# A change to a kernel

A Trainium2 kernel in Tile. Each change is traced through the code before it is run; then its result is given, and at the end why.

## The inputs

From the reference program:

~~~python
D_MODEL = 2048
BATCH = 1
SEQ = 512
DEPTH = 1
D_HGRN = D_MODEL // 2
HGRN_HEAD_DIM = 128
HGRN_HEADS = D_HGRN // HGRN_HEAD_DIM
D_POOL = D_MODEL - D_HGRN
POOL_WINDOWS = (2, 4, 8, 16)
POOL_GROUPS = len(POOL_WINDOWS)
POOL_GROUP_DIM = D_POOL // POOL_GROUPS
D_MIX = D_HGRN + D_POOL
D_IN = 4 * D_HGRN + D_POOL
D_FF = ((8 * D_MODEL // 3 + 255) // 256) * 256
CONV_WIDTH = 3
CHUNK = 64
N_MOD = 6
EPS = 1e-6
kernel_name = 'hymba_style_hgrn2_pool_hybrid'
_drawn_inputs = setup_inputs
def setup_inputs(seed: int = 0):
    key = jax.random.key(seed)
    ks = jax.random.split(key, 17)
    f32 = jnp.float32
    def nrm(k, shape, scale):
        return jax.random.normal(k, shape, f32) * scale
    def gain(k, shape):
        return 1.0 + 0.02 * jax.random.normal(k, shape, f32)
    return {
        'x': nrm(ks[0], (BATCH, SEQ, D_MODEL), 1.0),
        'c': nrm(ks[1], (BATCH, D_MODEL), 1.0),
        'ada_w': nrm(ks[2], (DEPTH, D_MODEL, N_MOD * D_MODEL), 0.5 * D_MODEL ** -0.5),
        'ada_b': nrm(ks[3], (DEPTH, N_MOD * D_MODEL), 0.01),
        'mix_norm_g': gain(ks[4], (DEPTH, D_MODEL)),
        'w_in': nrm(ks[5], (DEPTH, D_MODEL, D_IN), D_MODEL ** -0.5),
        'hgrn_lower_bounds': nrm(ks[6], (DEPTH, D_HGRN), 0.1),
        'hgrn_norm_g': gain(ks[7], (DEPTH, HGRN_HEAD_DIM)),
        'pool_w': nrm(ks[8], (DEPTH, POOL_GROUPS, POOL_GROUP_DIM, POOL_GROUP_DIM), POOL_GROUP_DIM ** -0.5),
        'pool_scale': gain(ks[9], (DEPTH, D_POOL)),
        'w_out': nrm(ks[10], (DEPTH, D_MIX, D_MODEL), D_MIX ** -0.5),
        'ffn_norm_g': gain(ks[11], (DEPTH, D_MODEL)),
        'w_up': nrm(ks[12], (DEPTH, D_MODEL, 2 * D_FF), D_MODEL ** -0.5),
        'conv_w': nrm(ks[13], (DEPTH, CONV_WIDTH, D_FF), CONV_WIDTH ** -0.5),
        'conv_b': nrm(ks[14], (DEPTH, D_FF), 0.01),
        'w_down': nrm(ks[15], (DEPTH, D_FF, D_MODEL), D_FF ** -0.5),
        'final_norm_g': gain(ks[16], (D_MODEL,)),
    }
def setup_inputs(seed=0):
    import zlib
    import numpy as np
    out = dict(_drawn_inputs(seed))
    spreads = {}
    factors = {'ada_b': 4.686,
     'mix_norm_g': 8.0,
     'hgrn_norm_g': 28.116,
     'pool_scale': 24.282,
     'ffn_norm_g': 23.299,
     'conv_b': 64.0,
     'final_norm_g': 8.374}
    for name, (base, spread) in spreads.items():
        noise = np.random.default_rng([zlib.crc32(name.encode()), seed]).standard_normal(out[name].shape)
        drawn = base * np.exp(spread * noise) if base else spread * noise
        out[name] = jnp.asarray(drawn.astype(out[name].dtype))
    for name, factor in factors.items():
        out[name] = (out[name] * factor).astype(out[name].dtype)
    return out
~~~

## The kernel

This version passes the check below. Parts that the changes do not touch are left out, as marked.

~~~python
from contextlib import ExitStack
from functools import partial
import concourse.bass as bass
import concourse.tile as tile
from concourse import mybir
from concourse._compat import with_exitstack
F32 = mybir.dt.float32
F32R = mybir.dt.float32r
U8 = mybir.dt.uint8
AF = mybir.ActivationFunctionType
ALU = mybir.AluOpType
P = 128
T = 512
KT = 16
NH = 8
NCH = T // P
NJ = 44
NP0 = 3
SD = (7, 7, 6)
JD = (4,)
NSP = sum(SD)
NDS = 16 * sum(JD[:-1]) // 8
EPS = 1e-6
LEVELS = (1, 2, 4, 8, 16, 32, 64)
MASKED = (1, 2, 4, 8, 16)
U = 1024
BORD = list(range(16))
PLU = ((16, 16), (19, 19), (16, 16), (16, 48), (16, 16), (13, 13), (16, 16))
C_G1, C_AB, C_G2, C_FG = 0, 16, 112, 128
C_LB, C_NG, C_PS, C_CW, C_CB = 144, 152, 153, 161, 293
C_ID, C_IC, C_N = 337, 465, 481
@with_exitstack
def trunk_kernel(ctx: ExitStack, tc: tile.TileContext, x, c, ada, w_in, w_qft, pool_w, w_out, w_up, w_ds, w_dn, cst, msk, out):
    nc = tc.nc
    V, A, G, E = nc.vector, nc.scalar, nc.gpsimd, nc.tensor
    cp = ctx.enter_context(tc.tile_pool(name="cp", bufs=1))
    sp = ctx.enter_context(tc.tile_pool(name="sp", bufs=1))
    tp = ctx.enter_context(tc.tile_pool(name="tp", bufs=73))
    rp = ctx.enter_context(tc.tile_pool(name="rp", bufs=9))
    wp = ctx.enter_context(tc.tile_pool(name="wp", bufs=3))
    dp = ctx.enter_context(tc.tile_pool(name="dp", bufs=2, space=bass.MemoryType.DRAM))
    pm = ctx.enter_context(tc.tile_pool(name="pm", bufs=4, space=bass.MemoryType.PSUM))
    ph = ctx.enter_context(tc.tile_pool(name="ph", bufs=4, space=bass.MemoryType.PSUM))
    def tt(dt=F32, n=T):
        return tp.tile([P, T], dt, tag="t", name="t")[:, :n]
    def th():
        return sp.tile([P, 256], F32, tag="th", bufs=6, name="th")
    def mm_ps():
        return pm.tile([P, T], F32, tag="mm", name="mm")
    def sm_ps():
        return ph.tile([P, T], F32, tag="sm", name="sm")
    cs = cp.tile([P, C_N], F32, name="cs")
    mk = cp.tile([P, len(MASKED) * 256], U8, name="mk")
    ident = cs[:, C_ID:C_ID + P]
    eps = cp.tile([P, 1], F32, name="eps")
    V.memset(eps, EPS)
    ones_m = cp.tile([P, P], F32, name="ones_m")
    V.memset(ones_m, 1.0 / (P * KT))
    ones_h = cp.tile([P, P], F32, name="ones_h")
    V.memset(ones_h, 1.0 / (P * P))
    ca = [rp.tile([P, U], F32, tag="raw", name="ca") for _ in range(2)]
    for i in range(2):
        nc.sync.dma_start(ca[i], c[:, i * U:(i + 1) * U].partition_broadcast(P))
    for i in range(2):
        A.activation(ca[i], ca[i], AF.Silu)
    lbt = cp.tile([P, NH], F32, name="lbt")
    oml = cp.tile([P, NH], F32, name="oml")
    lp = cp.tile([P, NH], F32, name="lp")
    lr = cp.tile([P, NH], F32, name="lr")
    lraw = cs[:, C_LB:C_LB + NH]
    def exp_ln_table():
        tc.keep_in_program_order(A.preload_act_table_set("natural_log_exp_and_others"))
    exp_ln_table()
    mods = [cp.tile([P, KT], F32, name=f"mod{i}") for i in range(6)]
    def gemv_load(src):
        rs = [rp.tile([P, U], F32, tag="raw", name="raw") for _ in range(2)]
        for i, r in enumerate(rs):
            nc.sync.dma_start(r, src[:, i * U:(i + 1) * U])
        return rs
    def gemv(src, vec, rs=None):
        a = sp.tile([P, 2], F32, tag="acc", bufs=4, name="acc")
        for i, r in enumerate(rs or gemv_load(src)):
            V.scalar_tensor_tensor(out=r, in0=r, scalar=1.0, in1=vec[i], op0=ALU.mult, op1=ALU.mult,
                                   accum_out=a[:, i:i + 1])
        return a
    def ada_tile(m, k, rows=None):
        a = gemv(ada[m * KT + k], ca, rows and rows.pop(k))
        if (m, k) == (1, 0):
            nc.sync.dma_start(cs, cst)
        b = cs[:, C_AB + m * KT + k:C_AB + m * KT + k + 1]
        V.scalar_tensor_tensor(out=mods[m][:, k:k + 1], in0=a[:, 0:1], scalar=a[:, 1:2], in1=b,
                               op0=ALU.add, op1=ALU.add)
    def split_weights(r, n, place=(0, 0)):
        w = wp.tile([P, 2 * U + P], F32R, tag="w", name="w")
        a, b = place
        b += 64 * (b < a)
        h, l = w[:, a:a + n], w[:, U + b:U + b + n]
        A.copy(h, r)
        V.tensor_tensor(l, r, h.bitcast(F32), op=ALU.subtract)
        return h, l
    class Stream:
        def __init__(self, aps, ahead, prep):
            self.aps, self.ahead, self.prep = aps, ahead, prep
            self.raw, self.hl, self.nr, self.np, self.i = {}, {}, 0, 0, -1
        def load(self, upto):
            while self.nr < len(self.aps) and self.nr <= upto:
                r = rp.tile([P, U], F32, tag="raw", name="raw")
                nc.sync.dma_start(r, self.aps[self.nr])
                self.raw[self.nr] = r
                self.nr += 1
        def get(self):
            self.i += 1
            n = (self.i + self.prep) // 2
            self.load(n + self.ahead)
            while self.np < len(self.aps) and self.np <= n:
                self.hl[self.np] = split_weights(self.raw.pop(self.np), U)
                self.np += 1
            u, half = divmod(self.i, 2)
            h, l = self.hl[u] if half == 0 else self.hl.pop(u)
            sl = slice(half * T, (half + 1) * T)
            return h[:, sl], l[:, sl]
    def mm3(o, wH, wL, mH, mL, start, stop):
        E.matmul(o, wH, mH, start=start, stop=False)
        E.matmul(o, wH, mL, start=False, stop=False)
        E.matmul(o, wL, mH, start=False, stop=stop)
    def rstd_of(ps, n=T):
        r = tt(n=n)
        A.activation(r, ps, AF.Ln, bias=eps)
        A.activation(r, r, AF.Exp, scale=-0.5)
        return r
    def hl_tiles():
        return (tp.tile([P, T], F32R, tag="t", name="hh"), tp.tile([P, T], F32R, tag="t", name="hl"))
    def split_scaled(src, sc):
        h, l = hl_tiles()
        A.activation(h, src, AF.Copy, scale=sc)
        V.scalar_tensor_tensor(out=l, in0=src, scalar=sc, in1=h.bitcast(F32), op0=ALU.mult, op1=ALU.subtract)
        return h, l
    def split_shifted(src, sh):
        h, l = hl_tiles()
        A.activation(h, src, AF.Identity, bias=sh)
        V.scalar_tensor_tensor(out=l, in0=src, scalar=sh, in1=h.bitcast(F32), op0=ALU.add, op1=ALU.subtract)
        return h, l
    def split(src, pool=False):
        h, l = hl_tiles()
        A.copy(h, src)
        (G if pool else V).tensor_tensor(l, src, h.bitcast(F32), op=ALU.subtract)
        return h, l
    def sumsq(ssa, k, t, eng):
        if k == 0:
            A.activation(ssa, t, AF.Square)
        else:
            s = tt(n=t.shape[-1])
            A.activation(s, t, AF.Square)
            eng.tensor_tensor(ssa, ssa, s, op=ALU.add)
    units = [w_in[i] for i in range(80)] + [w_out[2 * f + i] for i in range(2) for f in range(KT)]
    units += [w_up[j, q] for j in range(NP0) for q in range(4)]
    st = Stream(units, ahead=0, prep=2)
    accs = [mm_ps() for _ in range(4)] + [sm_ps() for _ in range(4)]
    xs, hs = [], []
    ssa = tt()
    a1 = cp.tile([P, KT], F32, name="a1")
    for k in range(KT):
        ada_tile(1, k)
        xt = tt()
        nc.sync.dma_start(xt, x[k])
        V.scalar_tensor_tensor(out=a1[:, k:k + 1], in0=mods[1][:, k:k + 1], scalar=1.0, in1=cs[:, C_G1 + k:C_G1 + k + 1],
                               op0=ALU.add, op1=ALU.mult)
        sumsq(ssa, k, xt, V)
        xs.append(xt)
        hs.append(split_scaled(xt, a1[:, k:k + 1]))
        for f in range(8):
            if f % 4 == 0:
                wH, wL = st.get()
            sl = slice((f % 4) * P, (f % 4 + 1) * P)
            mm3(accs[f], wH[:, sl], wL[:, sl], hs[k][0], hs[k][1], k == 0, k == KT - 1)
    st.ahead, st.prep = 1, 3
    mf = tt(n=len(MASKED) * 64)
    nc.sync.dma_start(mf, msk)
    for i in range(len(MASKED)):
        G.tensor_copy(mk[:, i * 256:(i + 1) * 256].rearrange("p (n c) -> p n c", n=NCH),
                      mf[:, i * 64:(i + 1) * 64].unsqueeze(1).broadcast_to([P, NCH, 64]))
    V.tensor_tensor(lp, lraw, lraw, op=ALU.subtract)
    A.activation(lp, lp, AF.Exp)
    V.reciprocal(lr, lp)
    V.tensor_tensor(lp, lp, lr, op=ALU.mult)
    V.tensor_tensor(lbt, lp, lp, op=ALU.subtract)
    V.tensor_scalar(lbt, lbt, 0.0, 1.0, ALU.max, ALU.min)
# ... lines 188 to 205 left out
    biases = cp.tile([P, KT + 2 * NP0], F32, name="biases")
    ngs = cp.tile([P, 1], F32, name="ngs")
    V.tensor_scalar(ngs, cs[:, C_NG:C_NG + 1], float(P) ** -0.5, None, ALU.mult)
    def log_sig(z):
        a = tt()
        A.activation(a, z, AF.Abs)
        A.activation(a, a, AF.Exp, scale=-1.0)
        A.activation(a, a, AF.Ln, bias=1.0)
        V.scalar_tensor_tensor(out=a, in0=z, scalar=0.0, in1=a, op0=ALU.min, op1=ALU.subtract)
        return a
    def silu_batch(items):
        for z, b in items:
            tc.keep_in_program_order(A.activation(z, z, AF.Silu, bias=b))
        exp_ln_table()
    def bias_col(f):
        b = BORD.index(f)
        return biases[:, b:b + 1]
    def biased(f):
        z = raw_z.pop(f)
        if f < KT:
            V.tensor_scalar(z, z, bias_col(f), None, ALU.add)
        return z
    def zi(hd, f):
        return 2 * hd + f + (hd >= 4) * 8
    def have(hd, f):
        i = zi(hd, f)
        return nbias[0] > BORD.index(i) if i < KT else i in raw_z
    def fin_q(hd):
        if hd % 2 == 0:
            items = []
            for i in range(2):
                f = zi(hd + i, 0)
                qs[hd + i] = raw_z.pop(f)
                items.append((qs[hd + i], bias_col(f) if f < KT else 0.0))
            silu_batch(items)
        A.activation(qs[hd], qs[hd], AF.Copy, scale=oml[:, hd:hd + 1])
    def fin_f(hd):
        z = biased(zi(hd, 1))
        m = log_sig(z)
        r = tt()
        V.tensor_tensor(r, m, z, op=ALU.subtract)
        kk = tt()
        A.activation(kk, r, AF.Exp)
        A.activation(z, z, AF.Exp, scale=-1.0)
        A.activation(z, z, AF.Ln, scale=lbt[:, hd:hd + 1], bias=1.0)
        V.tensor_tensor(m, m, z, op=ALU.add)
        ks[hd], lfs[hd], rs[hd] = kk, m, r
    def chunks(t):
        return t.rearrange("p (n t) -> p n t", n=NCH)
    def hgrn(hd):
# ... lines 256 to 263 left out
        X = {}
        sls = [slice(n * P, (n + 1) * P) for n in range(NCH)]
        def vw(t, h):
            return t.rearrange("p (b u h) -> p b u h", u=2, h=h)
        def cw(t, h):
            return t[:, :256].rearrange("p (b h) -> p b h", h=h)
        def diag_pe():
            X["d"] = d = sm_ps()
            for sl in sls:
                E.matmul(d[:, sl], kk[:, sl], q[:, sl], start=True, stop=True)
        def diag_cp():
            X["sc"] = sc = tt()
            V.tensor_tensor(chunks(sc), chunks(X.pop("d")), ident.unsqueeze(1).broadcast_to([P, NCH, P]), op=ALU.mult)
# ... lines 277 to 280 left out
            def ends(u):
                return cv[:, :, u, h - 1:h].broadcast_to([P, nb, h])
# ... lines 283 to 307 left out
        def lev_cp(li):
            h = LEVELS[li]
            s, sc = X.pop(("s", li)), X["sc"]
            if h in MASKED:
                V.copy_predicated(vw(sc, h)[:, :, 1, :], cw(mk[:, li * 256:(li + 1) * 256], h), cw(s, h))
            else:
                w = 2 * h
                for b in range(P // w):
                    src = s[b * w:b * w + h, :256].rearrange("p (n b h) -> p n b h", n=NCH, h=h)[:, :, b, :]
                    A.copy(chunks(sc[b * w:b * w + h])[:, :, b * w + h:b * w + w], src)
        def fin_vec():
            ce = chunks(c_)
            X["el"] = el = sp.tile([P, NCH], F32, tag="el", bufs=4, name="el")
            A.activation(el, ce[:, :, P - 1], AF.Exp)
            X["kd"] = r_
            A.activation(r_, r_, AF.Exp)
            A.activation(c_, c_, AF.Exp)
            V.tensor_tensor(q, q, c_, op=ALU.mult)
        def kt_pe():
            kd = X.pop("kd")
            X["kp"] = kp = sm_ps()
            for n in range(NCH - 1):
                E.transpose(kp[:, sls[n]], kd[:, sls[n]], ident)
        def kt_cp():
            X["kT"] = kT = tt()
            A.copy(kT[:, :3 * P], X.pop("kp")[:, :3 * P])
        def s_pe():
            kT, v = X.pop("kT"), vs[hd // 4]
            X["dS"] = dS = sm_ps()
            for n in range(NCH - 1):
                E.matmul(dS[:, sls[n]], kT[:, sls[n]], v[n][:, f0:f0 + P], start=True, stop=True)
        def s_cp():
            dS, el = X.pop("dS"), X.pop("el")
            X["S"] = S = tt()
            A.copy(S[:, sls[0]], dS[:, sls[0]])
            for n in range(1, NCH - 1):
                V.scalar_tensor_tensor(out=S[:, sls[n]], in0=S[:, sls[n - 1]], scalar=el[:, n:n + 1], in1=dS[:, sls[n]],
                                       op0=ALU.mult, op1=ALU.add)
        def o_pe():
            S, sc, v = X.pop("S"), X.pop("sc"), vs[hd // 4]
            X["o"] = o = sm_ps()
            for n in range(NCH):
                E.matmul(o[:, sls[n]], v[n][:, f0:f0 + P], sc[:, sls[n]], start=True, stop=n == 0)
                if n:
                    E.matmul(o[:, sls[n]], S[:, sls[n - 1]], q[:, sls[n]], start=False, stop=True)
        def o_cp():
            o = X.pop("o")
            X["sq"] = sq = tt()
            A.activation(sq, o, AF.Square)
            X["y"] = y = tt()
            A.activation(y, o, AF.Copy, scale=ngs)
        def n_pe():
            X["n"] = nrm = sm_ps()
            E.matmul(nrm, ones_h, X.pop("sq"), start=True, stop=True)
        def n_cp():
            y = X.pop("y")
            V.tensor_tensor(y, y, rstd_of(X.pop("n")), op=ALU.mult)
            ys[hd] = y
        def nop():
            pass
# ... lines 368 to 383 left out
    def fin_u(ui):
# ... lines 385 to 397 left out
        hd_ = sp.tile([P, 16], F32, tag="uh", bufs=2, name="uh")
        V.tensor_tensor(hd_[:, :w - 1], p[:, :w - 1], cs[:, C_IC:C_IC + w - 1], op=ALU.mult)
        V.scalar_tensor_tensor(out=p, in0=p, scalar=1.0 / w, in1=b, op0=ALU.mult, op1=ALU.subtract)
# ... lines 401 to 403 left out
        V.tensor_tensor(l, p, h.bitcast(F32), op=ALU.subtract)
        pooled[ui] = (h, l)
        yield
    POOLW = (2, 4, 8, 16)
    def pool_all():
        for gi in range(4):
# ... lines 410 to 413 left out
            r = rp.tile([P, U], F32, tag="raw", name="raw")
# ... lines 415 to 436 left out
    def pump(n=1):
        for _ in range(n):
            i = 0
            while i < len(bg):
                r = next(bg[i], None)
                if r is None:
                    bg.pop(i)
                elif r:
                    i += 1
                else:
                    break
    pq = []
    def pump_pool():
        while pq:
            try:
                next(pq[0])
                break
            except StopIteration:
                pq.pop(0)
    def bcast_vec(m):
        ps = sm_ps()
        E.transpose(ps[:KT, :P], m, ident)
        row = sp.tile([KT, P], F32, tag="row", bufs=2, name="row")
        A.copy(row, ps[:KT, :P])
        d = dp.tile([KT, P], F32, tag="dv", name="dv")
# ... lines 462 to 464 left out
        for i in range(2):
            r = rp.tile([P, U], F32, tag="raw", name="sb")
# ... lines 467 to 469 left out
    def bias_all():
        sb = bcast_vec(mods[0])
        yield
        for f in range(KT):
            a = gemv(w_qft[f], sb)
            V.tensor_tensor(biases[:, f:f + 1], a[:, 0:1], a[:, 1:2], op=ALU.add)
            nbias[0] += 1
            yield
    def std_tile(srcs, o, side=None):
        n = len(srcs)
        for k in range(n):
            if k % 4 == 0:
                wH, wL = st.get()
            sl = slice((k % 4) * P, (k % 4 + 1) * P)
            mm3(o, wH[:, sl], wL[:, sl], srcs[k][0], srcs[k][1], k == 0, k == n - 1)
            if side is not None and k % 4 == 3:
                side()
    adaq = [(0, k) for k in range(KT)]
    def mk_side(pumps=0.0, adas=0.0, bgs=0.0, pools=0.0):
        acc = [0.0, 0.0, 0.0, 0.0]
        def f():
            for i, (r, fn) in enumerate(((pumps, pump), (adas, ada_next), (bgs, lambda: next(bgen, None)), (pools, pump_pool))):
                acc[i] += r
                while acc[i] >= 1:
                    acc[i] -= 1
                    fn()
        return f
    def ada_next():
        if adaq:
            ada_tile(*adaq.pop(0))
    def x_scale():
        for k in range(KT):
            V.scalar_tensor_tensor(out=xs[k], in0=xs[k], scalar=a1[:, k:k + 1], in1=rb0, op0=ALU.mult, op1=ALU.mult)
            yield
# ... lines 504 to 506 left out
    def resplit1():
        for k in range(len(hs_new), len(hs_new) + 4):
            hs_new.append(split_shifted(xs[k], mods[0][:, k:k + 1]))
# ... lines 510 to 516 left out
        V.tensor_tensor(z, o, rb0, op=ALU.mult)
# ... lines 518 to 523 left out
    def proj_i(g, side):
# ... lines 525 to 535 left out
        for n in range(NCH):
            t = tt()
            A.copy(t, o[n])
            vs[g].append(t)
    bg += [hgrn(hd) for hd in range(4)]
    proj_i(0, mk_side(pumps=0.5, bgs=0.4))
    pq += [pool_all()]
    sd = mk_side(pumps=0.75, adas=0.25, bgs=0.32, pools=0.5)
    for f in range(8, 16):
        o = mm_ps()
        std_tile(hs, o, side=sd)
        z = tt()
        A.copy(z, o)
        raw_z[f + 8] = z
        if f % 2:
            bg.append(hgrn(f // 2))
    proj_i(1, mk_side(pumps=0.75, adas=0.5, pools=0.5))
    for _ in bgen:
# ... lines 554 to 556 left out
    for hd in range(8):
        o = mm_ps()
        std_tile(hs, o, side=sd)
        t = tt()
        A.copy(t, o)
        gs.append(t)
    while pq:
        pump_pool()
    x1 = []
    hs = [split(ys.pop(k)) for k in range(NH, 2 * NH)]
    sd = mk_side(pumps=1, adas=0.5)
    def gate_silu():
        silu_batch([(t, 0.0) for t in gs])
    def gate_y():
        for hd in range(8):
            if hd in ys and gs[hd] is not None:
                V.tensor_tensor(ys[hd], ys[hd], gs[hd], op=ALU.mult)
                gs[hd] = None
    for f in range(KT):
        xr = tt()
        nc.sync.dma_start(xr, x[f])
        o = mm_ps()
        std_tile(hs, o, side=sd)
        V.scalar_tensor_tensor(out=xr, in0=o, scalar=mods[2][:, f:f + 1], in1=xr, op0=ALU.mult, op1=ALU.add)
        x1.append(xr)
        if f == 3:
            gate_silu()
        if f > 3:
            gate_y()
    while bg:
        pump()
        gate_y()
    hs = [split(ys.pop(k)) for k in range(NH)]
    while len(adaq) > KT:
        ada_next()
    a2 = cp.tile([P, KT], F32, name="a2")
    V.scalar_tensor_tensor(out=a2, in0=mods[4], scalar=1.0, in1=cs[:, C_G2:C_G2 + KT], op0=ALU.add, op1=ALU.mult)
    h2 = []
    def scaled(k):
        h2.append(split_scaled(x1[k], a2[:, k:k + 1]))
    sd = mk_side(adas=0.2)
    ssa = tt()
    for f in range(KT):
        o = mm_ps()
        std_tile(hs, o, side=sd)
        V.scalar_tensor_tensor(out=x1[f], in0=o, scalar=mods[2][:, f:f + 1], in1=x1[f], op0=ALU.mult, op1=ALU.add)
        sumsq(ssa, f, x1[f], V)
        if f < 8:
            scaled(f)
    for k in range(8, KT):
        scaled(k)
    def up_mm(hs, mid=None, post=None):
        oa, ov = mm_ps(), mm_ps()
        for kh in range(2):
            for o in (oa, ov):
                for k in (8 * kh, 8 * kh + 4):
                    wH, wL = st.get()
                    for i in range(4):
                        sl = slice(i * P, (i + 1) * P)
                        mm3(o, wH[:, sl], wL[:, sl], *hs[k + i], k + i == 0, k + i == KT - 1)
                    if post is not None:
                        post()
                if o is oa and kh == 0 and mid is not None:
                    mid()
        return oa, ov
    def glu(j, a, v):
        t = tt()
        w0, w1, w2 = (cs[:, C_CW + i * NJ + j:C_CW + i * NJ + j + 1] for i in range(3))
        A.activation(t, a, AF.Identity, scale=w2, bias=cs[:, C_CB + j:C_CB + j + 1])
        V.scalar_tensor_tensor(out=t[:, 1:], in0=a[:, :T - 1], scalar=w1, in1=t[:, 1:], op0=ALU.mult, op1=ALU.add)
        V.scalar_tensor_tensor(out=t[:, 2:], in0=a[:, :T - 2], scalar=w0, in1=t[:, 2:], op0=ALU.mult, op1=ALU.add)
        A.activation(t, t, AF.Silu)
        V.tensor_tensor(t, t, v, op=ALU.mult)
        return t
    P1, Q5, P2, P7, Q3, P6, Q4 = SEQ = range(7)
    BANK = {Q5: "W", Q3: "W", P1: "X", P2: "X", P7: "Z", Q4: "Z", P6: "Y"}
    class Fast:
        def __init__(self, groups):
            self.groups = groups
            self.events = {}
            self.hl, self.raw = {}, {}
            self.at = -100
            for n in range(len(groups)):
                s = 7 * n
                self.put(s - 7, partial(self.load, n, "T", 1))
                self.put(s - 7, partial(self.load, n, P1, 0))
                self.put(s - 4, partial(self.load, n, P2, 2))
                self.put(s - 3, partial(self.first, n))
                self.put(s - 2, partial(self.load, n, Q3, 3))
                self.put(s + 3, partial(self.split, n, P6, "T", False))
                self.put(s + 3, partial(self.fourth, n))
                self.put(s - 1, partial(self.split, n, Q5, "T", False))
                self.put(s - 1, partial(self.dsum, n, "T", 3))
                for i in (P1, P2, P7, Q3):
                    self.put(s + i - 2, partial(self.split, n, i, i, i != P2))
                self.put(s + 4, partial(self.split, n, Q4, "T", True))
        def put(self, step, fn):
            self.events.setdefault(step, []).append(fn)
        def load(self, n, key, q):
            r = self.new(n)
            nc.sync.dma_start(r, self.groups[n][q])
            self.raw[n, key] = r
        def new(self, n):
            return rp.tile([P, U], F32, tag="raw", name="raw")[:, :self.groups[n][0].shape[-1]]
        def first(self, n):
            r = self.new(n)
            V.tensor_tensor(r, self.raw[n, P1], self.raw[n, "T"], op=ALU.add)
            self.raw[n, P7] = self.raw[n, "T"]
            self.raw[n, "T"] = r
            self.dsum(n, P7, 3)
        def dsum(self, n, key, q):
            G.dma_start(self.raw[n, key], self.groups[n][q], accum_op=ALU.add)
        def fourth(self, n):
            t = self.raw[n, "T"]
            V.tensor_tensor(t, t, self.raw.pop((n, P2)), op=ALU.add)
        def split(self, n, i, key, drop):
            self.hl[n, i] = split_weights(self.raw[n, key], self.groups[n][0].shape[-1], PLU[i])
            if drop:
                del self.raw[n, key]
        def upto(self, step):
            for s in range(self.at + 1, step + 1):
                for fn in self.events.pop(s, ()):
                    fn()
            self.at = max(self.at, step)
    groups, off = [[w_up[j, q] for q in range(4)] for j in range(NP0, NJ)], 0
    for m in SD:
        for _ in range(8):
            groups.append([])
            for _ in range(4):
                groups[-1].append(w_ds[off:off + P * m * P].rearrange("(p n) -> p n", p=P))
                off += P * m * P
    fast = Fast(groups)
    nstep = [0]
    def product(n, i, opnd, banks):
        fast.upto(nstep[0])
        nstep[0] += 1
        wH, wL = fast.hl.pop((n, i))
        o = banks[BANK[i]][:, :256]
        first = i in (Q5, P1, P7, P6)
        for k in range(len(opnd)):
            sl = slice(k * P, (k + 1) * P)
            mH, mL = opnd[k]
            E.matmul(o, wH[:, sl], mH, start=first and k == 0, stop=False, skip_group_check=True)
            E.matmul(o, wH[:, sl], mL, start=False, stop=False, skip_group_check=True)
            E.matmul(o, wL[:, sl], mH, start=False, stop=k == len(opnd) - 1, skip_group_check=True)
    def new_banks():
        return {"X": mm_ps(), "Z": mm_ps(), "Y": sm_ps(), "W": sm_ps()}
    def split2(src):
        h, l = split(src)
        return [(h[:, i * 256:(i + 1) * 256], l[:, i * 256:(i + 1) * 256]) for i in range(2)]
    rb2, raws = [], []
    x1d = dp.tile([KT, P, T], F32, tag="x1d", name="x1d", bufs=1)
    def mid():
        ps = sm_ps()
        E.matmul(ps, ones_m, ssa, start=True, stop=True)
        rb2.append(rstd_of(ps))
    for f in range(KT):
        nc.sync.dma_start(x1d[f], x1[f])
    hop = {i: [] for i in range(7)}
    A1, A2 = [], []
    def make_a():
        for k in range(KT):
            V.scalar_tensor_tensor(out=x1[k], in0=x1[k], scalar=a2[:, k:k + 1], in1=rb2[0], op0=ALU.mult, op1=ALU.mult)
            if k % 2 == 0:
                A1.append(tt())
                A2.append(tt())
            c = slice((k % 2) * 256, (k % 2 + 1) * 256)
            A.activation(A1[-1][:, c], x1[k][:, :256], AF.Identity, bias=mods[3][:, k:k + 1])
            A.activation(A2[-1][:, c], x1[k][:, 256:], AF.Identity, bias=mods[3][:, k:k + 1])
            if k % 4 == 3:
                yield
        x1.clear()
    def make_h():
        for m in range(4):
            hop[P1] += split2(A1[m])
        yield
        S1 = []
        for m in range(4):
            t = tt()
            V.tensor_tensor(t, A2[m], A2[m + 4], op=ALU.subtract)
            S1.append(t)
            hop[Q5] += split2(t)
        yield
        for m in range(4):
            hop[P2] += split2(A1[m + 4])
        yield
        for m in range(4):
            V.tensor_tensor(A2[m], A1[m], A2[m], op=ALU.subtract)
            hop[P7] += split2(A2[m])
        yield
        for m in range(4):
            V.tensor_tensor(S1[m], A1[m], S1[m], op=ALU.subtract)
            V.tensor_tensor(A1[m + 4], A1[m + 4], S1[m], op=ALU.subtract)
            hop[Q3] += split2(A1[m + 4])
        yield
        for m in range(4):
            hop[P6] += split2(S1[m])
        yield
        for m in range(4):
            hop[Q4] += split2(A2[m + 4])
    ma, mh = make_a(), make_h()
    vec2 = []
    bload = {}
    def bias_load(i):
        if i < 2 * NP0:
            bload[i] = gemv_load(w_qft[KT + i])
    def bias2(i):
        a = gemv(None, vec2[0], bload.pop(i))
        V.tensor_tensor(biases[:, KT + i:KT + i + 1], a[:, 0:1], a[:, 1:2], op=ALU.add)
        if i == 2 * NP0 - 1:
            vec2.clear()
    ad = dp.tile([NJ - 2 * NSP, P, T], F32, tag="ad", name="ad", bufs=1)
    od = dp.tile([7, NSP, P, 256], F32, tag="od", name="od", bufs=1)
    OIX = {P2: 0, Q4: 1, Q5: 2, P7: 3, Q3: 4, P6: 5, P1: 6}
    held = {}
    def emit(j, t):
        if j >= 2 * NSP:
            nc.sync.dma_start(ad[j - 2 * NSP], t)
            return
        held[j] = t
        if j ^ 1 not in held:
            return
        p = j // 2
        a, b = held.pop(2 * p), held.pop(2 * p + 1)
        s, r = tt(), tt()
        lo, hi = slice(0, 256), slice(256, 512)
        V.tensor_tensor(s[:, lo], a[:, hi], b[:, hi], op=ALU.subtract)
        V.tensor_tensor(s[:, hi], a[:, lo], a[:, hi], op=ALU.subtract)
        V.tensor_tensor(r[:, hi], a[:, lo], s[:, lo], op=ALU.subtract)
        V.tensor_tensor(r[:, lo], b[:, lo], r[:, hi], op=ALU.subtract)
        for i, q in ((0, b), (2, s), (4, r)):
            nc.sync.dma_start(od[i:i + 2, p].rearrange("i p t -> p i t"), q.rearrange("p (i t) -> p i t", i=2))
        nc.sync.dma_start(od[6, p], a[:, lo])
    def late(jj):
        for i in (2 * jj, 2 * jj + 1):
            V.tensor_scalar(raws[i], raws[i], biases[:, KT + i:KT + i + 1], None, ALU.add)
        emit(jj, glu(jj, raws[2 * jj], raws[2 * jj + 1]))
        raws[2 * jj] = raws[2 * jj + 1] = None
    sides = [None, [lambda: next(ma, None)] * 4 + [partial(bias_load, 0), partial(bias2, 0), partial(bias_load, 1), partial(bias2, 1)],
             [partial(bias_load, 2), partial(bias2, 2), partial(bias_load, 3), partial(bias2, 3)]]
    def side2():
        q = sides[jj]
        if q:
            q.pop(0)()
        elif jj == NP0 - 1:
            next(mh, None)
    for jj in range(NP0):
        pr = up_mm(h2, mid if jj == 0 else None, side2 if jj else None)
        for o in pr:
            z = tt()
            V.tensor_tensor(z, o, rb2[0], op=ALU.mult)
            raws.append(z)
        if jj == 0:
            while adaq:
                ada_next()
            vec2.append(bcast_vec(mods[3]))
        if jj == NP0 - 2:
            fast.upto(-5)
    h2.clear()
    todo = {(1, P7): partial(late, 0), (2, P1): partial(bias_load, 4), (2, Q4): partial(bias2, 4), (3, P7): partial(late, 1),
            (4, P1): partial(bias_load, 5), (4, Q4): partial(bias2, 5), (5, P7): partial(late, 2)}
    arow = {}
    def ada_load(k):
        arow[k] = gemv_load(ada[5 * KT + k])
    for k in range(KT):
        todo[7 + 2 * k, P1] = partial(ada_load, k)
        todo[7 + 2 * k, Q4] = partial(ada_tile, 5, k, arow)
    def group(n, opnds, ready=None, done=None):
        b = new_banks()
        a, v = tt(), tt()
        u, e = th(), th()
        for i in SEQ:
            if ready is not None:
                ready(i)
            product(n, i, opnds[i], b)
            X, Y, Z, W = (b[k][:, :256] for k in "XYZW")
            if i == P1:
                A.copy(u, X)
            elif i == Q5:
                A.copy(e, W)
            elif i == P2:
                A.copy(a[:, :256], X)
            elif i == P7:
                V.tensor_tensor(e, e, Z, op=ALU.subtract)
            elif i == P6:
                V.tensor_tensor(u, u, Y, op=ALU.subtract)
                V.tensor_tensor(v[:, 256:], e, u, op=ALU.subtract)
                V.tensor_tensor(v[:, :256], W, u, op=ALU.subtract)
            elif i == Q4:
                V.tensor_tensor(a[:, 256:], Z, u, op=ALU.add)
            if done is not None:
                done(i)
            if (n, i) in todo:
                todo.pop((n, i))()
        return a, v
    def hop_ready(i):
        while len(hop[i]) < 8:
            next(mh, None)
    seq = [(f, k) for ci, n in enumerate(JD) for f in range(KT) for k in range(n)]
    class Down:
        def __init__(self):
            self.raw, self.hl, self.nl, self.ns, self.at = {}, {}, 0, 0, 0
        def load(self, upto):
            while self.nl < min(upto, w_dn.shape[0]):
                r = rp.tile([P, U], F32, tag="raw", name="raw")
                nc.sync.dma_start(r, w_dn[self.nl])
                self.raw[self.nl] = r
                self.nl += 1
        def split(self, upto):
            while self.ns < min(upto, NDS):
                self.hl[self.ns] = split_weights(self.raw.pop(self.ns), U)
                self.ns += 1
        def get(self):
            u, c = divmod(self.at, 8)
            if c == 0:
                self.load(u + 6)
                self.split(u + 3)
                self.hl.pop(u - 1, None)
            self.at += 1
            wH, wL = self.hl[u]
            return wH[:, c * P:(c + 1) * P], wL[:, c * P:(c + 1) * P]
    dn = Down()
    dact = []
    def act_pair(p):
        r = rp.tile([P, U], F32, tag="raw", name="raw")
        nc.sync.dma_start(r.rearrange("p (i t) -> p i t", i=2), ad[2 * p:2 * p + 2].rearrange("i p t -> p i t"))
        for i in range(2):
            dact.append(split(r[:, i * T:(i + 1) * T]))
    npair = [0]
    def act_more(upto):
        while npair[0] < upto:
            act_pair(npair[0])
            npair[0] += 1
    dop = []
    def operands(c, i):
        p0, m = sum(SD[:c]), SD[c]
        res = []
        for q in range(0, m, 4):
            w = min(4, m - q)
            r = rp.tile([P, U], F32, tag="raw", name="raw")
            nc.sync.dma_start(r[:, :w * 256].rearrange("p (m t) -> p m t", m=w),
                              od[OIX[i], p0 + q:p0 + q + w].rearrange("m p t -> p m t"))
            for g in range(0, w, 2):
                src = r[:, g * 256:(g + min(2, w - g)) * 256]
                if w - g > 1:
                    res += split2(src)
                else:
                    t = tp.tile([P, T], F32R, tag="t", name="hh")
                    h, l = t[:, :256], t[:, 256:]
                    A.copy(h, src)
                    V.tensor_tensor(l, src, h.bitcast(F32), op=ALU.subtract)
                    res.append((h, l))
        return res
    def handover(c, old):
        def f(i):
            old[i] = None
            if c < len(SD):
                dop[c][i] = operands(c, i)
            else:
                act_more(min(JD[0] // 2, i))
                if i >= P6:
                    if NDS:
                        dn.load(2 * (i - P6) + 2)
                        dn.split(i - P6 + 1)
                    else:
                        ws_next()
        return f
    for m in SD:
        dop.append({})
    x1 += [None] * KT
    def x1_load(f):
        if f < KT:
            x1[f] = tt()
            nc.sync.dma_start(x1[f], x1d[f])
    ws = []
    def ws_next():
        u = NDS + len(ws) // 2
        if u < w_dn.shape[0]:
            dn.load(u + 4)
            r = dn.raw.pop(u)
            ws.extend(split(r[:, i * T:(i + 1) * T]) for i in range(2))
    pend = None
    for n in range(NJ - NP0):
        r = (n + NP0,) + group(n, hop, hop_ready if n == 0 else None, handover(0, hop) if n == NJ - NP0 - 1 else None)
        if pend is not None:
            emit(pend[0], glu(*pend))
        pend = r
    emit(pend[0], glu(*pend))
    ng = NJ - NP0
    for c in range(len(SD)):
        for f in range(8):
            if c == 0:
                x1_load(f)
                x1_load(f + 8)
            a, v = group(ng, dop[c], None, handover(c + 1, dop[c]) if f == 7 else None)
            ng += 1
            for i, q in ((f + 8, v), (f, a)):
                V.scalar_tensor_tensor(out=x1[i], in0=q, scalar=mods[5][:, i:i + 1], in1=x1[i], op0=ALU.mult, op1=ALU.add)
    act_more(JD[0] // 2)
    for ci, n in enumerate(JD[:-1]):
        nxt = sum(JD[:ci + 2]) // 2
        for f in range(KT):
            o = mm_ps() if f % 2 else sm_ps()
            for k in range(n):
                wH, wL = dn.get()
                mm3(o, wH, wL, *dact[k], k == 0, k == n - 1)
            if f >= 4 and f % 2 == 0:
                act_more(min(nxt, npair[0] + 1))
            if ci == len(JD) - 2 and f >= 6 and f % 2 == 0:
                ws_next()
            V.scalar_tensor_tensor(out=x1[f], in0=o, scalar=mods[5][:, f:f + 1], in1=x1[f], op0=ALU.mult, op1=ALU.add)
        act_more(nxt)
        del dact[:n]
    exp_ln_table()
    ssa = tt()
    HT = T // 2
    n = JD[-1]
    for hf in range(2):
        c0 = slice(hf * HT, (hf + 1) * HT)
        xf = [x1[f][:, c0] for f in range(KT)]
        sl2 = []
        for f in range(KT):
            if f % 2 == 0:
                ws_next()
            wH, wL = ws[f]
            o = (mm_ps() if f % 2 else sm_ps())[:, :HT]
            for k in range(n):
                sl = slice(k * P, (k + 1) * P)
                mm3(o, wH[:, sl], wL[:, sl], dact[k][0][:, c0], dact[k][1][:, c0], k == 0, k == n - 1)
            V.scalar_tensor_tensor(out=xf[f], in0=o, scalar=mods[5][:, f:f + 1], in1=xf[f], op0=ALU.mult, op1=ALU.add)
            if f < KT - 2:
                sumsq(ssa[:, c0], f, xf[f], V)
            else:
                sl2.append(tt(n=HT))
                A.activation(sl2[-1], xf[f], AF.Square)
        for f in range(KT):
            A.activation(xf[f], xf[f], AF.Copy, scale=cs[:, C_FG + f:C_FG + f + 1])
        ps = sm_ps()[:, :HT]
        E.matmul(ps, ones_m, ssa[:, c0], start=True, stop=False)
        E.matmul(ps, ones_m, sl2[0], start=False, stop=False)
        E.matmul(ps, ones_m, sl2[1], start=False, stop=True)
        rb = rstd_of(ps, HT)
        for g in range(4):
            ob = rp.tile([P, U], F32, tag="raw", name="ob")
            for i in range(4):
                f = 4 * g + i
                (G if i == 2 else V).tensor_tensor(ob[:, i * HT:(i + 1) * HT], xf[f], rb, op=ALU.mult)
            nc.sync.dma_start(out[4 * g:4 * g + 4, :, c0].rearrange("f p t -> p f t"),
                              ob.rearrange("p (f t) -> p f t", f=4))
def _layout(inputs):
    import numpy as np
    def ac(a):
        return np.ascontiguousarray(a)
    def cols(v):
        return v.reshape(-1, P).T
    x = ac(inputs["x"][0].T).reshape(KT, P, T)
    ada = ac(inputs["ada_w"][0].T).reshape(96, P, KT * P)
    def std(w):
        k, f = w.shape
        w = w.reshape(2, k // 2 // P, P, f // P, P).transpose(3, 0, 2, 1, 4)
        return ac(w).reshape(2 * (f // P), P, U)
# ... lines 1018 to 1025 left out
    qfu = np.concatenate([qf[:, :4].reshape(2048, 8, P), u.reshape(2048, 8, P)], axis=1)[:, BORD]
    up0 = np.stack([inputs["w_up"][0][:, (h * NJ + j) * P:(h * NJ + j + 1) * P] for j in range(NP0) for h in range(2)], axis=1)
    w_qft = ac(np.concatenate([qfu, up0], axis=1).transpose(1, 2, 0))
    pool_w = ac(inputs["pool_w"][0].reshape(4, 2, P, 256).transpose(0, 2, 1, 3)).reshape(4, P, 512)
    wo = inputs["w_out"][0]
    w_out = std(np.concatenate([wo[1024:], wo[:1024]], axis=0))
    w_up = ac(inputs["w_up"][0].reshape(2, 8, P, 2, NJ, P).transpose(4, 0, 3, 2, 1, 5)).reshape(NJ, 4, P, U)
    wd = inputs["w_down"][0].reshape(NJ, P, KT, P)
    w_ds, p0 = [], 0
    for m in SD:
        w = wd[2 * p0:2 * (p0 + m)].reshape(m, 2, P, 2, 8, P).transpose(4, 1, 3, 2, 0, 5)
        w_ds.append(ac(w).reshape(-1))
        p0 += m
    w_ds = np.concatenate(w_ds)
    wd = wd[2 * NSP:]
    w_dn = np.concatenate([wd[sum(JD[:i]):sum(JD[:i + 1])].transpose(2, 0, 1, 3).reshape(-1, P, P) for i in range(len(JD))])
    w_dn = ac(w_dn.reshape(-1, 8, P, P).transpose(0, 2, 1, 3)).reshape(-1, P, U)
    cw = inputs["conv_w"][0]
    t = np.arange(16)
# ... lines 1045 to 1048 left out
        np.eye(P, dtype=np.float32), np.broadcast_to((1.0 / (t + 1)).astype(np.float32), (P, 16)),
# ... lines 1050 to 1052 left out
    for h in MASKED:
        j = np.arange(64)[None, :]
        tpos = (j // h) * 2 * h + h + j % h
        ms.append(((s // (2 * h) == tpos // (2 * h)) & (s % (2 * h) < h)).astype(np.float32))
    msk = np.concatenate(ms, axis=1)
    return [x, ac(inputs["c"]), ada, ac(w_in), w_qft, pool_w, w_out, w_up, w_ds, w_dn, ac(cst), ac(msk)]
def kernel(**inputs):
    import numpy as _np
# ... lines 1061 to 1066 left out
    for i, a in enumerate(_layout({k: _np.asarray(v) for k, v in inputs.items()})):
        arrays[f"in_{i}_dram"] = a
        args.append(nc.dram_tensor(f"in_{i}_dram", a.shape, _mybir.dt.from_np(a.dtype), kind="ExternalInput").ap())
    args.append(nc.dram_tensor("out_0_dram", (KT, P, T), F32, kind="ExternalOutput").ap())
# ... lines 1071 to 1076 left out
~~~

## The check

Each version is built for the chip and then run in the instruction-level simulator with its race detector on. The run must end, and the outputs must be finite and agree with the reference within bounds. A version can fail by a data race, a semaphore race, a deadlock, NaN or inf, wrong values, a read of memory that it has not written, or a refusal by the build. The simulator fills memory that was never written with NaN and refuses most reads of bytes that still belong to an earlier tile. Tile gives a tile its slot at its first write; tiles of one tag take their slots in the order in which the code first writes them, while other ready work may be reordered; a deadlock over slots is found when the kernel is built. The race detector takes semaphore waits and drains, with what follows from them, as order. Queue order serves between TensorE's matmuls and transposes, except in the row-tile case below; on another engine it does not order a compute instruction's write after an earlier compute instruction's read, whatever the distance. It also counts as data races, when nothing orders them, two engines on one PSUM bank and 32-partition quadrant, reads included; two matmuls from different row tiles of one tiling mode into one bank and quadrant; and two Pool instructions in which different Q7 cores both read or both write the same 16 partitions, the cores being counted from each operand's start partition. A wait on an engine's compute instruction covers its earlier compute instructions. Most reads of SBUF or PSUM bytes last written under another tensor's name are refused, padding included.

## Change 1, to the kernel above

~~~diff
--- before.py
+++ after.py
@@ -16,8 +16,9 @@
 NCH = T // P
 NJ = 44
 NP0 = 3
-SD = (7, 7, 6)
-JD = (4,)
+SD = (6, 6, 6)
+MID = (3, 3, 2)
+JD = (4, 4)
 NSP = sum(SD)
 NDS = 16 * sum(JD[:-1]) // 8
 EPS = 1e-6
@@ -83,8 +84,8 @@
             V.scalar_tensor_tensor(out=r, in0=r, scalar=1.0, in1=vec[i], op0=ALU.mult, op1=ALU.mult,
                                    accum_out=a[:, i:i + 1])
         return a
-    def ada_tile(m, k, rows=None):
-        a = gemv(ada[m * KT + k], ca, rows and rows.pop(k))
+    def ada_tile(m, k):
+        a = gemv(ada[m * KT + k], ca)
         if (m, k) == (1, 0):
             nc.sync.dma_start(cs, cst)
         b = cs[:, C_AB + m * KT + k:C_AB + m * KT + k + 1]
@@ -631,13 +632,21 @@
     P1, Q5, P2, P7, Q3, P6, Q4 = SEQ = range(7)
     BANK = {Q5: "W", Q3: "W", P1: "X", P2: "X", P7: "Z", Q4: "Z", P6: "Y"}
     class Fast:
-        def __init__(self, groups):
+        def __init__(self, groups, extra):
             self.groups = groups
             self.events = {}
             self.hl, self.raw = {}, {}
             self.at = -100
+            self.start = []
+            u = 0
             for n in range(len(groups)):
-                s = 7 * n
+                for _ in range(extra.get(n, 0)):
+                    s = 7 * n + u
+                    self.put(s - 4, partial(self.load_plain, u))
+                    self.put(s - 2, partial(self.split_plain, u))
+                    u += 1
+                s = 7 * n + u
+                self.start.append(s)
                 self.put(s - 7, partial(self.load, n, "T", 1))
                 self.put(s - 7, partial(self.load, n, P1, 0))
                 self.put(s - 4, partial(self.load, n, P2, 2))
@@ -656,6 +665,12 @@
             r = self.new(n)
             nc.sync.dma_start(r, self.groups[n][q])
             self.raw[n, key] = r
+        def load_plain(self, u):
+            r = rp.tile([P, U], F32, tag="raw", name="raw")
+            nc.sync.dma_start(r, w_dn[u])
+            self.raw["p", u] = r
+        def split_plain(self, u):
+            self.hl["p", u] = split_weights(self.raw.pop(("p", u)), U)
         def new(self, n):
             return rp.tile([P, U], F32, tag="raw", name="raw")[:, :self.groups[n][0].shape[-1]]
         def first(self, n):
@@ -685,7 +700,8 @@
             for _ in range(4):
                 groups[-1].append(w_ds[off:off + P * m * P].rearrange("(p n) -> p n", p=P))
                 off += P * m * P
-    fast = Fast(groups)
+    NU = NJ - NP0
+    fast = Fast(groups, {NU + 8 * c: m for c, m in enumerate(MID)})
     nstep = [0]
     def product(n, i, opnd, banks):
         fast.upto(nstep[0])
@@ -816,11 +832,22 @@
     todo = {(1, P7): partial(late, 0), (2, P1): partial(bias_load, 4), (2, Q4): partial(bias2, 4), (3, P7): partial(late, 1),
             (4, P1): partial(bias_load, 5), (4, Q4): partial(bias2, 5), (5, P7): partial(late, 2)}
     arow = {}
-    def ada_load(k):
-        arow[k] = gemv_load(ada[5 * KT + k])
-    for k in range(KT):
-        todo[7 + 2 * k, P1] = partial(ada_load, k)
-        todo[7 + 2 * k, Q4] = partial(ada_tile, 5, k, arow)
+    def ada_load(i):
+        arow[i] = r = rp.tile([P, U], F32, tag="raw", name="raw")
+        nc.sync.dma_start(r, ada[5 * KT + i // 2][:, i % 2 * U:(i % 2 + 1) * U])
+    def ada_half(i):
+        if i % 2 == 0:
+            arow["a"] = sp.tile([P, 2], F32, tag="acc", bufs=4, name="acc")
+        a, r, k = arow["a"], arow.pop(i), i // 2
+        V.scalar_tensor_tensor(out=r, in0=r, scalar=1.0, in1=ca[i % 2], op0=ALU.mult, op1=ALU.mult,
+                               accum_out=a[:, i % 2:i % 2 + 1])
+        if i % 2:
+            b = cs[:, C_AB + 5 * KT + k:C_AB + 5 * KT + k + 1]
+            V.scalar_tensor_tensor(out=mods[5][:, k:k + 1], in0=a[:, 0:1], scalar=a[:, 1:2], in1=b,
+                                   op0=ALU.add, op1=ALU.add)
+    for i in range(2 * KT):
+        todo[7 + i, P2] = partial(ada_load, i)
+        todo[7 + i, P6] = partial(ada_half, i)
     def group(n, opnds, ready=None, done=None):
         b = new_banks()
         a, v = tt(), tt()
@@ -876,6 +903,7 @@
             wH, wL = self.hl[u]
             return wH[:, c * P:(c + 1) * P], wL[:, c * P:(c + 1) * P]
     dn = Down()
+    dn.nl = NDS
     dact = []
     def act_pair(p):
         r = rp.tile([P, U], F32, tag="raw", name="raw")
@@ -888,42 +916,38 @@
             act_pair(npair[0])
             npair[0] += 1
     dop = []
-    def operands(c, i):
+    oraw = {}
+    def oload(c, i):
         p0, m = sum(SD[:c]), SD[c]
-        res = []
+        oraw[c, i] = []
         for q in range(0, m, 4):
             w = min(4, m - q)
             r = rp.tile([P, U], F32, tag="raw", name="raw")
             nc.sync.dma_start(r[:, :w * 256].rearrange("p (m t) -> p m t", m=w),
                               od[OIX[i], p0 + q:p0 + q + w].rearrange("m p t -> p m t"))
+            oraw[c, i].append((r, w))
+    def osplit(c, i):
+        dop[c][i] = []
+        for r, w in oraw.pop((c, i)):
             for g in range(0, w, 2):
-                src = r[:, g * 256:(g + min(2, w - g)) * 256]
-                if w - g > 1:
-                    res += split2(src)
-                else:
-                    t = tp.tile([P, T], F32R, tag="t", name="hh")
-                    h, l = t[:, :256], t[:, 256:]
-                    A.copy(h, src)
-                    V.tensor_tensor(l, src, h.bitcast(F32), op=ALU.subtract)
-                    res.append((h, l))
-        return res
-    def handover(c, old):
+                dop[c][i] += split2(r[:, g * 256:(g + 2) * 256])
+    for c, m in enumerate(MID):
+        F = fast.start[NU + 8 * c]
+        M = F - m
+        for i, t in zip(SEQ, (M - 4, M - 2, M, M + 1, M + 2, F + 1, F + 3)):
+            fast.put(t - 3, partial(oload, c, i))
+            fast.put(t, partial(osplit, c, i))
+    def release(old, c):
         def f(i):
             old[i] = None
-            if c < len(SD):
-                dop[c][i] = operands(c, i)
-            else:
-                act_more(min(JD[0] // 2, i))
+            if c == len(SD):
+                act_more(JD[0] // 2 + min(JD[1] // 2, i))
                 if i >= P6:
-                    if NDS:
-                        dn.load(2 * (i - P6) + 2)
-                        dn.split(i - P6 + 1)
-                    else:
-                        ws_next()
+                    ws_next()
         return f
     for m in SD:
         dop.append({})
-    x1 += [None] * KT
+    x1[:] = [None] * KT
     def x1_load(f):
         if f < KT:
             x1[f] = tt()
@@ -936,37 +960,42 @@
             r = dn.raw.pop(u)
             ws.extend(split(r[:, i * T:(i + 1) * T]) for i in range(2))
     pend = None
-    for n in range(NJ - NP0):
-        r = (n + NP0,) + group(n, hop, hop_ready if n == 0 else None, handover(0, hop) if n == NJ - NP0 - 1 else None)
+    for n in range(NU):
+        r = (n + NP0,) + group(n, hop, hop_ready if n == 0 else None, release(hop, 0) if n == NU - 1 else None)
         if pend is not None:
             emit(pend[0], glu(*pend))
         pend = r
     emit(pend[0], glu(*pend))
-    ng = NJ - NP0
+    act_more(JD[0] // 2)
+    ng, up = NU, 0
+    def middle(u):
+        fast.upto(nstep[0])
+        nstep[0] += 1
+        wH, wL = fast.hl.pop(("p", u))
+        for f in (2 * u, 2 * u + 1):
+            if x1[f] is None:
+                x1_load(f)
+            o = mm_ps() if f % 2 else sm_ps()
+            for k in range(JD[0]):
+                sl = slice((f % 2 * JD[0] + k) * P, (f % 2 * JD[0] + k + 1) * P)
+                mm3(o, wH[:, sl], wL[:, sl], *dact[k], k == 0, k == JD[0] - 1)
+            V.scalar_tensor_tensor(out=x1[f], in0=o, scalar=mods[5][:, f:f + 1], in1=x1[f], op0=ALU.mult, op1=ALU.add)
     for c in range(len(SD)):
+        if c == 0:
+            for f in range(2 * MID[0]):
+                x1_load(f)
+        for _ in range(MID[c]):
+            middle(up)
+            up += 1
         for f in range(8):
-            if c == 0:
-                x1_load(f)
-                x1_load(f + 8)
-            a, v = group(ng, dop[c], None, handover(c + 1, dop[c]) if f == 7 else None)
+            for i in (f, f + 8):
+                if x1[i] is None:
+                    x1_load(i)
+            a, v = group(ng, dop[c], None, release(dop[c], c + 1) if f == 7 else None)
             ng += 1
             for i, q in ((f + 8, v), (f, a)):
                 V.scalar_tensor_tensor(out=x1[i], in0=q, scalar=mods[5][:, i:i + 1], in1=x1[i], op0=ALU.mult, op1=ALU.add)
-    act_more(JD[0] // 2)
-    for ci, n in enumerate(JD[:-1]):
-        nxt = sum(JD[:ci + 2]) // 2
-        for f in range(KT):
-            o = mm_ps() if f % 2 else sm_ps()
-            for k in range(n):
-                wH, wL = dn.get()
-                mm3(o, wH, wL, *dact[k], k == 0, k == n - 1)
-            if f >= 4 and f % 2 == 0:
-                act_more(min(nxt, npair[0] + 1))
-            if ci == len(JD) - 2 and f >= 6 and f % 2 == 0:
-                ws_next()
-            V.scalar_tensor_tensor(out=x1[f], in0=o, scalar=mods[5][:, f:f + 1], in1=x1[f], op0=ALU.mult, op1=ALU.add)
-        act_more(nxt)
-        del dact[:n]
+    del dact[:JD[0]]
     exp_ln_table()
     ssa = tt()
     HT = T // 2
~~~

### Trace

**Step 1. The diff by hunk.**
- Constants: `SD = (6, 6, 6)`, `MID = (3, 3, 2)`, `JD = (4, 4)`. They give `NSP` = 18 and `NDS` = 8.
- `ada_tile` loses `rows`.
- `Fast` takes `extra`, keeps `start`, and gains `load_plain` (tag "raw") and `split_plain` (tag "w").
- `fast` is built with `{41: 3, 49: 3, 57: 2}`.
- `ada_load` and `ada_half` handle one half row each: one "raw" tile, columns of `acc`, `mods[5]`.
- `dn.nl = NDS`.
- `operands` becomes `oload` ("raw") and `osplit` ("t"), run from `fast` events. `handover` becomes `release`.
- Main loop: `act_more(2)` after the last `emit`, a new `middle` (PSUM "mm"/"sm"), with `x1_load` for f = 0..5 before it. The `Down` loop is removed, and `del dact[:4]` is added.

**Step 2. Shapes and layout.** `ad` has 44 - 36 = 8 rows and `sum(JD)` = 8. `w_dn` holds 2·16·4 = 128 blocks, so 16 units. Units 0..7 serve `JD[0]` with two f of four k each, which matches `(f % 2 * JD[0] + k) * P`. Units 8..15 serve the tail, and `ws_next` starts at u = 8. With `dn.nl = 8`, `dn.load(12)` loads 8..11 before the pop. `w_ds` pieces are P·6·P long and tiles are cut to 768 columns. For m = 6 the raws have w = 4 and w = 2, both even, so `split2` on g = 0, 2 and g = 0 stays inside them. The shapes hold.

**Step 3. Halved ada rows.** i = 0..31 run in groups 7..38. Load comes after P2 and use after P6. Column 0 of `a` is written for even i and column 1 for odd i, before `scalar=a[:, 1:2]` is read. The last use of `ca` is in group 38, and `mods[5]` is first read in `middle`. Both `ca` slots are free from then on. Closed by `todo[7 + i, P6]`.

**Step 4. Step numbers.** Units 0, 1, 2 have s = 287, 288, 289, and `start[41]` = 290. Group 40 takes steps 280..286, `middle(0..2)` take 287..289, and group 41 starts at 290. Later, `start[49]` = 349 and `start[57]` = 407. The counters `nstep` and `start` agree. Plain units load at 283, 284, 285 and split at 285, 286, 287.

**Step 5. Tag "w", 3 slots.** Every split runs two steps before its product, plain units included. At step n the tiles of n, n+1 and n+2 are live, which is three. Each slot is freed by matmuls already supplied with weights. No trouble here.

**Step 6. Tag "t", 73 slots.** `dop[c]` holds 7·6 = 42, `x1` holds 16, `dact` 8, `a` and `v` 2, which is 68. Before that `hop` holds 56. `osplit(0, P1)` comes at 283, after `hop` P1, Q5 and P2 had their last products at 280..282. The count is within 73. Only order could hurt.

**Step 7. Tag "raw", 9 slots, around group 40.** For c = 0, F = 290 and M = 287. `osplit` times are 283, 285, 287, 288, 289, 291, 293. `oload` times are 280, 282, 284, 285, 286, 288, 290. Each `oload` takes two raws.

After all events up to step 286:
- Group 41: `T` and `P1` (loaded at 283), `P2` (286). That is 3.
- `oload` P2 (284), P7 (285) and Q3 (286), none split. That is 6.
- Plain unit 2 (285), to be split at 287. That is 1.
- Group 40: Q3 was split at 282, `P2` was freed at 283 by `fourth`, and its `T` was split for Q4 at 284. Nothing is left.
- Plain 0 and 1 were split at 285 and 286.

Ten tiles stand against nine slots. Does this alone block? Not yet: `split_plain(2)` needs only a "w" slot, freed by earlier products, so other ready work may free that raw. Nine remain.

**Step 8. The next raw in code order.** After group 40 the code runs `emit(pend[0], glu(*pend))` and then `act_more(JD[0] // 2)`. That calls `act_pair(0)`: `r = rp.tile([P, U], F32, tag="raw", name="raw")`, filled by DMA. It needs a slot while these nine are held: group 41's T, P1 and P2, and three `oload` pairs.

Can group 41's go?
- `T` and `P1` are read by `first` at 287, which writes a new raw `r`. That raw is later in tag order than the `act_pair` raw. `T` and `P1` also have later splits.
- `P2` has its last read in `fourth`, step 293, which needs the same new `T`.

None of the three can be released.

Can the `oload` raws go? Their only readers are `osplit(0, P2)` at 287, P7 at 288 and Q3 at 289, all run by `fast.upto` inside `middle` or later. Each reader starts with `A.copy(h, src)` into a new tile of tag "t". In code order `act_pair` comes first: `dact.append(split(r[:, i * T:(i + 1) * T]))` writes tag "t" tiles before those. Tiles of one tag are first written in code order, so the `osplit` tiles wait for the `act_pair` tiles, although "t" slots are free. The `act_pair` tiles need `r`, which needs a raw slot.

**Step 9. The cycle.** The `act_pair(0)` raw waits for a slot. Every slot is held by a tile whose release needs either a later raw (group 41) or a later "t" tile (`osplit`). Those "t" tiles wait behind the splits of that same raw. Reordering other ready work does not help, since both tag orders are fixed.

**Step 10. Does the count rest on anything uncertain?** `ca` and `vec2` are finished by groups 38 and 4. If either still held slots, the squeeze would be tighter. The unprinted functions allocate no raw at this point. The old code loaded and split inside one `operands` call, so no unsplit operand raw stood across `act_more`. The removed block took its `act_more` after the groups.

As a cross-check on earlier counts above nine, the `bias_load` of group 2 exceeds nine in plain code order too. There the older weight tiles leave through "w" splits that need no later raw, so that place resolves itself.

**Step 11. The remaining places.** At c = 1, M = 346. No `act_more` intervenes there, and the `osplit` tiles have no predecessor waiting for raw. `release` at c = 3 brings four pairs in total, and `del dact[:4]` leaves the last four. `middle` writes [P, 512] into one bank with start at k = 0 and stop at k = 3. `x1_load` for f = 0..5 precedes `middle`, and the rest are guarded by `is None`. The `od` rows are written well before step 280, since pair 17 is emitted after group 33. No second fault appears.

**Step 12. Weighing.** The values and indices look consistent. The slot cycle at `act_more(JD[0] // 2)` holds on every schedule and would be met while the kernel is built, before any simulated value. The forecast is a deadlock over the "raw" slots, tied to the order of tag "t".

Verdict before the run: it deadlocks (chance of passing: 10 in 100).

### Result

The version deadlocked.

~~~text
DeadlockException: Deadlock detected!
Tile w_16533 (needed by I-16534, InstTensorCopy from kernel.py::99) is waiting for a slot of tag 'w' (without tag= or offset=, a tile's tag is its name) of pool 'wp' (bufs=3); all of that tag's slots are held by w_16357, w_16405, w_16485.
Tile raw_16453 (needed by I-16454, InstDMACopy from kernel.py::910) is waiting for a slot of tag 'raw' (without tag= or offset=, a tile's tag is its name) of pool 'rp' (bufs=9); all of that tag's slots are held by raw_16283, raw_16285, raw_16329, raw_16331, raw_16374, raw_16376, raw_16408, raw_16410, raw_16412.
If the tiles on a line above must be live at the same time, raise bufs= for their tag or give some of them another tag.
  line 1100, in kernel: with _tile.TileContext(nc) as tc:
~~~

## Trying a fix

Step 9 found this cycle. raw_16453 is the `act_pair(0)` tile; its nine holders are group 41's T, P1, P2 and three `oload` pairs. w_16533, group 41's P1 split, waits behind `middle`'s matmuls on `dact`. `act_more` must run before the squeeze.

~~~diff
--- before.py
+++ after.py
@@ -966,6 +966,7 @@
             emit(pend[0], glu(*pend))
         pend = r
+        if n == NU - 2:
+            act_more(JD[0] // 2)
     emit(pend[0], glu(*pend))
-    act_more(JD[0] // 2)
     ng, up = NU, 0
     def middle(u):
~~~

After group 39, step 279 has run: four "raw" tiles are live and the first `oload` comes at 280, so both pairs fit. They read `ad` rows of j = 36 to 39, emitted by then. Tag "t" holds 56 `hop` tiles, 8 of `dact` and about 5 others, within 73. Later counts of ten raws leave through `osplit` or weight splits that need no later raw. A hidden second slot cycle there is the main risk. Chance of passing: 82 in 100.

The patched version passed the check.

The pass confirms that `act_more` after group 39 breaks the cycle and that the check finds no second fault behind it; the patched version was not run on a chip. It cures the fault: both pairs take their slots earlier, and the change otherwise stays. It gives up eight "t" slots held through group 40. "`act_more` must run before the squeeze" is too strong: operand loads in another tag, if SBUF has room for it, would also break the cycle.

## Why change 1 failed

The rule that decides the case is the check's: tiles of one tag are first written in code order, and a deadlock over slots is found when the kernel is built. The slot counts come from the code. Before the change, `operands` loaded and split in one call, and `act_more` for the first pairs began in the last product group, through `handover`. So no operand pair stood unread across a load of `act_pair`.

On a chip. The build stops while the instructions are being ordered, so no program exists and nothing reaches a chip.

The trace in hindsight. Steps 7 to 9 decided it, and their counts hold on a recount.

Step 5 is false in "Each slot is freed by matmuls already supplied with weights. No trouble here." The `middle` matmuls also need `dact`, so all three "w" slots stayed held.

The message fits the early split of plain unit 2: it has nine raw holders where ten tiles were counted. That the unprinted functions take no raw here rested on left-out lines; the nine holders fit it.

To carry over. When loads are moved ahead of their use in a small tag, list the tiles still to be read at each later first write of that tag. Where they fill the slots, check whether their readers wait for a later tile of this tag, or write another tag behind tiles that wait for this one.
